# Down-projection sets: VectorE adds the partial products to x straight from PSUM, in place of ScalarE snapshots

A Trainium2 kernel in raw Bass, reviewed for correctness before it was run.

## The reference

~~~python
import jax, jax.numpy as jnp
from jax import lax
import numpy as np
D_MODEL = 1024
BATCH = 1
SEQ = 512
DEPTH = 1
DEC_BATCH = 8
DEC_SEQ = 16
PAST_LEN = 256
CHUNK = 64
D_MIX = D_MODEL
D_CONV = D_MIX // 2
CONV_W = 3
N_HEADS = 8
HEAD_DIM = (D_MIX - D_CONV) // N_HEADS
N_KV_HEADS = 2
GROUP = N_HEADS // N_KV_HEADS
ROT_DIM = HEAD_DIM // 4
ROPE_THETA = 500000.0
N_IDX_HEADS = 8
IDX_DIM = 64
IDX_ROT_DIM = IDX_DIM // 4
TOP_K = 256
Q_BLOCK = 128
D_FF = 2816
EPS = 1e-6
SPLITS = (D_CONV, D_CONV, D_CONV,
          N_HEADS * HEAD_DIM, N_KV_HEADS * HEAD_DIM, N_KV_HEADS * HEAD_DIM,
          N_IDX_HEADS * IDX_DIM, IDX_DIM, N_IDX_HEADS)
D_IN = sum(SPLITS)
SPLIT_POINTS = tuple(int(s) for s in np.cumsum(SPLITS)[:-1])
kernel_name = 'hybrid_conv_dsa_macaron_stream_step'
def rmsnorm(x, g):
    xf = x.astype(jnp.float32)
    y = xf * lax.rsqrt(jnp.mean(xf * xf, axis=-1, keepdims=True) + EPS)
    return (y * g.astype(jnp.float32)).astype(x.dtype)
def swiglu(x, w_gate, w_up, w_down):
    return (jax.nn.silu(x @ w_gate) * (x @ w_up)) @ w_down
def rope_partial(x, pos, rot):
    half = rot // 2
    inv = ROPE_THETA ** (-jnp.arange(half, dtype=jnp.float32) * (2.0 / rot))
    ang = pos.astype(jnp.float32)[:, None] * inv[None, :]
    cos = jnp.cos(ang)[None, :, None, :]
    sin = jnp.sin(ang)[None, :, None, :]
    xr = x[..., :rot].astype(jnp.float32)
    x1, x2 = xr[..., :half], xr[..., half:]
    xr = jnp.concatenate([x1 * cos - x2 * sin, x1 * sin + x2 * cos], axis=-1).astype(x.dtype)
    return jnp.concatenate([xr, x[..., rot:]], axis=-1)
def dsa_attention(q, q_idx, w_idx, k, v, k_idx, q_pos, n_sel):
    B, T = q.shape[0], q.shape[1]
    S = k.shape[1]
    qb = Q_BLOCK if T % Q_BLOCK == 0 else T
    nb = T // qb
    key_pos = jnp.arange(S)
    def blocks(a):
        return jnp.moveaxis(a.reshape((B, nb, qb) + a.shape[2:]), 1, 0)
    def one_block(args):
        qq, qi, wi, pp = args
        limit = (pp // CHUNK + 1) * CHUNK
        adm = key_pos[None, :] < limit[:, None]
        dots = jnp.einsum('bthd,bsd->bths', qi.astype(jnp.float32), k_idx.astype(jnp.float32)) * (IDX_DIM ** -0.5)
        score = jnp.einsum('bths,bth->bts', jax.nn.relu(dots), wi.astype(jnp.float32))
        score = jnp.where(adm[None], score, -jnp.inf)
        _, sel = lax.top_k(score, n_sel)
        valid = sel < limit[None, :, None]
        k_sel = jax.vmap(lambda kb, ib: kb[ib])(k, sel)
        v_sel = jax.vmap(lambda vb, ib: vb[ib])(v, sel)
        qg = qq.reshape(B, qb, N_KV_HEADS, GROUP, HEAD_DIM)
        logits = jnp.einsum('btkgd,btnkd->btkgn', qg, k_sel).astype(jnp.float32) * (HEAD_DIM ** -0.5)
        logits = jnp.where(valid[:, :, None, None, :], logits, -jnp.inf)
        p = jax.nn.softmax(logits, axis=-1).astype(v.dtype)
        o = jnp.einsum('btkgn,btnkd->btkgd', p, v_sel)
        return o.reshape(B, qb, N_HEADS * HEAD_DIM)
    out = lax.map(one_block, (blocks(q), blocks(q_idx), blocks(w_idx), q_pos.reshape(nb, qb)))
    return jnp.moveaxis(out, 0, 1).reshape(B, T, N_HEADS * HEAD_DIM)
def trunk_layer(x, pos, k_past, v_past, idxk_past, conv_prev,
                ffn1_norm, ffn1_w_gate, ffn1_w_up, ffn1_w_down,
                mix_norm, w_in, conv_w, q_norm, k_norm, idx_k_norm, w_out,
                ffn2_norm, ffn2_w_gate, ffn2_w_up, ffn2_w_down):
    B, T, _ = x.shape
    x = x + 0.5 * swiglu(rmsnorm(x, ffn1_norm), ffn1_w_gate, ffn1_w_up, ffn1_w_down)
    h = rmsnorm(x, mix_norm)
    z = h @ w_in
    gb, gc, xv, q, k, v, qi, ki, wi = jnp.split(z, SPLIT_POINTS, axis=-1)
    u = gc * xv
    up = jnp.concatenate([conv_prev.astype(u.dtype), u], axis=1)
    conv = sum(up[:, j:j + T] * conv_w[j] for j in range(CONV_W))
    conv_out = gb * conv
    conv_state = up[:, up.shape[1] - (CONV_W - 1):]
    q = rope_partial(rmsnorm(q.reshape(B, T, N_HEADS, HEAD_DIM), q_norm), pos, ROT_DIM)
    k = rope_partial(rmsnorm(k.reshape(B, T, N_KV_HEADS, HEAD_DIM), k_norm), pos, ROT_DIM)
    v = v.reshape(B, T, N_KV_HEADS, HEAD_DIM)
    qi = rope_partial(qi.reshape(B, T, N_IDX_HEADS, IDX_DIM), pos, IDX_ROT_DIM)
    ki = rope_partial(rmsnorm(ki, idx_k_norm)[:, :, None, :], pos, IDX_ROT_DIM)[:, :, 0]
    wi = wi * (N_IDX_HEADS ** -0.5)
    k_all = jnp.concatenate([k_past.astype(k.dtype), k], axis=1)
    v_all = jnp.concatenate([v_past.astype(v.dtype), v], axis=1)
    ki_all = jnp.concatenate([idxk_past.astype(ki.dtype), ki], axis=1)
    L = k_all.shape[1]
    n_sel = max(1, min(TOP_K, L // 4))
    attn = dsa_attention(q, qi, wi, k_all, v_all, ki_all, pos, n_sel)
    x = x + jnp.concatenate([conv_out, attn], axis=-1) @ w_out
    x = x + 0.5 * swiglu(rmsnorm(x, ffn2_norm), ffn2_w_gate, ffn2_w_up, ffn2_w_down)
    return x, k, v, ki, conv_state
def setup_inputs(seed: int = 0) -> dict:
    key = jax.random.key(seed)
    ks = jax.random.split(key, 24)
    f32 = jnp.float32
    nrm = lambda k, shape, s: jax.random.normal(k, shape, f32) * s
    gain = lambda k, n: 1.0 + nrm(k, (DEPTH, n), 0.02)
    return {
        'x_prompt': nrm(ks[0], (BATCH, SEQ, D_MODEL), 1.0),
        'x_sample': nrm(ks[1], (DEC_BATCH, DEC_SEQ, D_MODEL), 1.0),
        'cache_k': nrm(ks[2], (DEPTH, DEC_BATCH, PAST_LEN, N_KV_HEADS, HEAD_DIM), 1.0),
        'cache_v': nrm(ks[3], (DEPTH, DEC_BATCH, PAST_LEN, N_KV_HEADS, HEAD_DIM), 1.0),
        'cache_idx_k': nrm(ks[4], (DEPTH, DEC_BATCH, PAST_LEN, IDX_DIM), 1.0),
        'state_conv': nrm(ks[5], (DEPTH, DEC_BATCH, CONV_W - 1, D_CONV), 0.5),
        'ffn1_norm': gain(ks[6], D_MODEL),
        'ffn1_w_gate': nrm(ks[7], (DEPTH, D_MODEL, D_FF), D_MODEL ** -0.5),
        'ffn1_w_up': nrm(ks[8], (DEPTH, D_MODEL, D_FF), D_MODEL ** -0.5),
        'ffn1_w_down': nrm(ks[9], (DEPTH, D_FF, D_MODEL), D_FF ** -0.5),
        'mix_norm': gain(ks[10], D_MODEL),
        'w_in': nrm(ks[11], (DEPTH, D_MODEL, D_IN), D_MODEL ** -0.5),
        'conv_w': nrm(ks[12], (DEPTH, CONV_W, D_CONV), CONV_W ** -0.5),
        'q_norm': gain(ks[13], HEAD_DIM),
        'k_norm': gain(ks[14], HEAD_DIM),
        'idx_k_norm': gain(ks[15], IDX_DIM),
        'w_out': nrm(ks[16], (DEPTH, D_MIX, D_MODEL), D_MIX ** -0.5),
        'ffn2_norm': gain(ks[17], D_MODEL),
        'ffn2_w_gate': nrm(ks[18], (DEPTH, D_MODEL, D_FF), D_MODEL ** -0.5),
        'ffn2_w_up': nrm(ks[19], (DEPTH, D_MODEL, D_FF), D_MODEL ** -0.5),
        'ffn2_w_down': nrm(ks[20], (DEPTH, D_FF, D_MODEL), D_FF ** -0.5),
    }
def reference(x_prompt, x_sample, cache_k, cache_v, cache_idx_k, state_conv,
              ffn1_norm, ffn1_w_gate, ffn1_w_up, ffn1_w_down,
              mix_norm, w_in, conv_w, q_norm, k_norm, idx_k_norm, w_out,
              ffn2_norm, ffn2_w_gate, ffn2_w_up, ffn2_w_down):
    Bp, Tp = x_prompt.shape[0], x_prompt.shape[1]
    Bs, Ts = x_sample.shape[0], x_sample.shape[1]
    past = cache_k.shape[2]
    pos_p = jnp.arange(Tp)
    pos_s = past + jnp.arange(Ts)
    dt = x_prompt.dtype
    empty_kv = jnp.zeros((Bp, 0, N_KV_HEADS, HEAD_DIM), dt)
    empty_ik = jnp.zeros((Bp, 0, IDX_DIM), dt)
    zero_conv = jnp.zeros((Bp, CONV_W - 1, D_CONV), dt)
    hp, hs = x_prompt, x_sample
    kp_l, vp_l, ip_l, cp_l, ks_l, vs_l, is_l, cs_l = [], [], [], [], [], [], [], []
    for l in range(DEPTH):
        w = (ffn1_norm[l], ffn1_w_gate[l], ffn1_w_up[l], ffn1_w_down[l],
             mix_norm[l], w_in[l], conv_w[l], q_norm[l], k_norm[l], idx_k_norm[l], w_out[l],
             ffn2_norm[l], ffn2_w_gate[l], ffn2_w_up[l], ffn2_w_down[l])
        hp, kp, vp, ip, cp = trunk_layer(hp, pos_p, empty_kv, empty_kv, empty_ik, zero_conv, *w)
        hs, ks_, vs, is_, cs = trunk_layer(hs, pos_s, cache_k[l], cache_v[l], cache_idx_k[l], state_conv[l], *w)
        kp_l.append(kp); vp_l.append(vp); ip_l.append(ip); cp_l.append(cp)
        ks_l.append(ks_); vs_l.append(vs); is_l.append(is_); cs_l.append(cs)
    k_prompt = jnp.stack(kp_l); v_prompt = jnp.stack(vp_l)
    idx_k_prompt = jnp.stack(ip_l); conv_prompt = jnp.stack(cp_l)
    k_sample = jnp.stack(ks_l); v_sample = jnp.stack(vs_l)
    idx_k_sample = jnp.stack(is_l); conv_sample = jnp.stack(cs_l)
    return (hp, hs, k_prompt, v_prompt, idx_k_prompt, conv_prompt, k_sample, v_sample, idx_k_sample, conv_sample)
_drawn_inputs = setup_inputs
def setup_inputs(seed=0):
    import zlib
    import numpy as np
    out = dict(_drawn_inputs(seed))
    spreads = {}
    factors = {'ffn1_norm': 3.549,
     'q_norm': 25.371,
     'k_norm': 8.607,
     'idx_k_norm': 3.037,
     'ffn2_norm': 8.0}
    for name, (base, spread) in spreads.items():
        noise = np.random.default_rng([zlib.crc32(name.encode()), seed]).standard_normal(out[name].shape)
        drawn = base * np.exp(spread * noise) if base else spread * noise
        out[name] = __import__('jax').numpy.asarray(drawn.astype(out[name].dtype))
    for name, factor in factors.items():
        out[name] = (out[name] * factor).astype(out[name].dtype)
    return out
~~~

## The kernel before

This version passed the check below.

Parts that the change does not touch are left out, as marked.

~~~python
from contextlib import ExitStack
import numpy as np
import concourse.bass as bass
from concourse import mybir
F32 = mybir.dt.float32
F32R = mybir.dt.float32r
BF16 = mybir.dt.bfloat16
ALU = mybir.AluOpType
ACT = mybir.ActivationFunctionType
AX = mybir.AxisListType
P = 128
D = 1024
C = D // P
F = 2816
NF = F // P
SEQ, NB, NT, PAST = 512, 8, 16, 256
TOK = SEQ + NB * NT
TT = TOK // P
HALF = TOK // 2
HD = 64
NG = 4
ROT = 8
KP = 128
KD = 68
PAD = 4
EPS = 1e-6
SD = PAST + P
TAKEN = -3.4e38
NEVER = -3.0e38
OFF = -1.0e30
MASKED = 1.0e30
BIG = 3.0e38
GU = NF
PLAIN = 4
PAIRS = (NF - PLAIN) // 2
SETS = 2 * PAIRS
TAIL = 16
REST_ORDER = ((0, 1, 2), (2, 0, 1))
REST, DSETS = 6, 8
DN = REST + DSETS
ALL_SETS = SETS + DSETS
Q4 = 4 * P
UF = GU + DN
OPERAND_ORDER = (tuple(range(7)), (1, 3, 2, 0, 4, 5, 6), (0, 4, 1, 2, 3, 5, 6))
U_TOK, U_CONV, U_OUT, U_FFN2 = UF, UF + 6, UF + 12, UF + 16
TOK_N = (420, 420, 512)
NJ = TT * len(TOK_N)
TOK_BANKS = (0, 1, 2, 3, 4, 5, 0, 1, 2, 3, 7, 0, 1, 2, 3)
X_PARTS = ((0, 1), (1, 2), (2, 4), (4, 6), (6, 8))
WARM_UP = 16
NPROJ, NOUT = 12, 8
def trunk(nc, xt, gu1, dn1, gu2, dn2, wtok, wconv, wout, small, gains, kcache, vcache, ikcache,
          conv_past, tables, bf_tables, x_keep, y_out, k_out, v_out, ik_out, conv_out):
    with ExitStack() as ctx:
        def sb(name, shape, dt=F32):
            return ctx.enter_context(nc.sbuf_tensor(name, shape, dt))
        def sem(name):
            return ctx.enter_context(nc.semaphore(name))
        ps = ctx.enter_context(nc.psum_tensor("ps", [P, 8, 512], F32))
        with ExitStack() as operands_scope:
            xr = operands_scope.enter_context(nc.sbuf_tensor("xr", [P, C, TOK], F32R))
        x = sb("x", [P, C, TOK])
        with ExitStack() as operands_scope:
            xh = operands_scope.enter_context(nc.sbuf_tensor("xh", [P, C, TOK], F32R))
            xl = operands_scope.enter_context(nc.sbuf_tensor("xl", [P, C, TOK], F32R))
            ht = operands_scope.enter_context(nc.sbuf_tensor("ht", [P, 6 * TOK], F32R))
# ... lines 67 to 94 left out
        with ExitStack() as ffn_scope:
            fs = lambda name, shape, dt=F32: ffn_scope.enter_context(nc.sbuf_tensor(name, shape, dt))
            with ExitStack() as sums_scope:
                xd = sums_scope.enter_context(nc.sbuf_tensor("xd", [P, 5, 2, 2 * TOK], F32))
            xs = fs("xs", [P, 5, 2, 2 * TOK], F32R)
            sums = fs("sums", [P, 2 * Q4])
            with ExitStack() as quart_scope:
                quart_r = quart_scope.enter_context(nc.sbuf_tensor("quart_r", [P, 4, HALF], F32R))
# ... lines 103 to 165 left out
        down_done = sem("down_done")
        prod_done = sem("prod_done")
        snap_ready = sem("snap_ready")
        sum_ready = sem("sum_ready")
        set_hi = sem("set_hi")
        set_lo = sem("set_lo")
        out_ready = sem("out_ready")
        quart_tanh = sem("quart_tanh")
        gated = sem("gated")
        pair_hid = sem("pair_hid")
        xn_ready = sem("xn_ready")
        xt_ready = sem("xt_ready")
        xo_hi = sem("xo_hi")
        xo_lo = sem("xo_lo")
        x_kept = sem("x_kept")
        x_back = [sem("x_back0"), sem("x_back1")]
        xh_ready = sem("xh_ready")
        xl_ready = sem("xl_ready")
        sq_ready = sem("sq_ready")
        sq_added = sem("sq_added")
        colsum_done = sem("colsum_done")
        var_ready = sem("var_ready")
        rstd_ready = sem("rstd_ready")
        diag_ready = sem("diag_ready")
        bcast_done = sem("bcast_done")
        rbc_ready = sem("rbc_ready")
        glu_g_ready = sem("glu_g_ready")
        glu_free = sem("glu_free")
        tanh_ready = sem("tanh_ready")
        glu_m_ready = sem("glu_m_ready")
        hid_ready = sem("hid_ready")
        hh_ready = sem("hh_ready")
        hl_ready = sem("hl_ready")
        rest_added = sem("rest_added")
        snap_added = sem("snap_added")
        set_added = sem("set_added")
        tok_job = sem("tok_job")
        tok_evac = sem("tok_evac")
        proj_job = sem("proj_job")
        proj_evac = sem("proj_evac")
        bank_full = {b: sem(f"bank{b}_full") for b in range(4, 8)}
        bank_free = {b: sem(f"bank{b}_free") for b in range(4, 8)}
        ikc_in = sem("ikc_in")
        kc_in = sem("kc_in")
        vc_in = sem("vc_in")
        dchain = sem("vector_chain")
        pchain = sem("gpsimd_chain")
        ki_ss_ready = sem("ki_ss_ready")
        k_ss_ready = sem("k_ss_ready")
        q_ss_ready = sem("q_ss_ready")
        head_rs_ready = sem("head_rs_ready")
        q_squared = sem("q_squared")
        ki_ready = sem("ki_ready")
        qi_ready = sem("qi_ready")
        k_ready = sem("k_ready")
        q_ready = sem("q_ready")
        wfold_ready = sem("wfold_ready")
        relu_used = sem("relu_used")
        dec_relu_used = sem("dec_relu_used")
        score_fill = sem("score_fill")
        mask0_ready = sem("mask0_ready")
        mask_ready = sem("mask_ready")
        conv_done = sem("conv_done")
        cvh_ready = sem("cvh_ready")
        cvl_ready = sem("cvl_ready")
        max_ready = sem("max_ready")
        p_ready = sem("p_ready")
        p_sample_ready = sem("p_sample_ready")
# ... lines 234 to 241 left out
        WITHOUT_PART = (12, 20, 28, 36)
        DOT_TILES = (3, 2)
        ATT_TILES = (3, 4, 2, 1, 0)
        ITEMS = [(t, n) for t in ATT_TILES for n in range(8)]
# ... lines 246 to 274 left out
        PROJ_SPLITS = {0: U_CONV + 5, item_of(9): U_OUT}
        QUARTERS = {14 + q: (U_OUT + 1, q) for q in range(4)}
        QUARTERS |= {item_of(15) + 1 + n: (U_OUT + 2, q) for q, n in enumerate((0, 1, 2, 6))}
        CONV_QUARTERS = (0, 1, 3, 5)
        TOK_OUTS = (2, 4, 6, 7)
        ROUNDS = {4: {0: 1, 1: 2, 2: 2, 3: 1, 4: 2, 5: 1},
                  2: {5: 1, 6: 2, 7: 1, 10: 1, 11: 1, 12: 1, 13: 1},
                  1: {n: 1 for n in (0, 1, 2, 3, 4, 5, 6, 7, 14, 15, 16, 17, 18, 19, 20, 21)}}
        CONV_SPLITS = {8: (0, 1), 9: (2, 3)}
# ... lines 284 to 356 left out
        X_SOURCE = (quadrant(0, 0), quadrant(1, 0),
# ... lines 358 to 360 left out
        H_SOURCE = (None,
# ... lines 362 to 366 left out
        RING = (0, 1, 2, 3, 4, 6, 5)
        W_PARTS = ((0, 2), (2, 4), (6, 7), (4, 6))
# ... lines 369 to 376 left out
        def wait_chunk(eng, k, c):
            if c % 2:
                eng.wait_ge(set_added, DSETS * k + 4 + c // 2 + 1)
            else:
                eng.wait_ge(out_ready, 3 * (ALL_SETS * k + SETS + 4 + c // 2) + 3)
        def pair_block(p):
            return (TAIL + PLAIN + 2 * p) % NF
# ... lines 384 to 387 left out
        def _(sp):
# ... lines 389 to 392 left out
            def ffn(k, gu, dn, kept):
# ... lines 394 to 409 left out
                with sp.Fori(1, PLAIN // 2 + 1) as i:
                    for s in range(2):
                        load(base + 2 * i + s, s, gu[2 * i + s], 2048)
                sp.wait_ge(set_lo, 3 * ALL_SETS * k + 3)
                with sp.Fori(PLAIN // 2 + 1, GU // 2) as i:
                    for s in range(2):
# ... lines 416 to 448 left out
            for c in range(C - 1):
                wait_chunk(sp, 1, c)
                sp.dma_start(y_out[:, c, :], x[:, c, :]).then_inc(y_stored, 16)
            sp.dma_start(y_out[:, C - 1, HALF:TOK], x[:, C - 1, HALF:TOK]).then_inc(y_stored, 16)
            wait_chunk(sp, 1, C - 1)
            sp.dma_start(y_out[:, C - 1, 0:HALF], x[:, C - 1, 0:HALF]).then_inc(y_stored, 16)
            sp.wait_ge(kv_stored, 64)
            sp.wait_ge(y_stored, 16 * (C + 1))
        @block.tensor
        def _(pe):
# ... lines 459 to 518 left out
            def set_unit(k, p, slot, first=False):
                g = ALL_SETS * k + 2 * p + slot
                U = U_FFN2 * k + PLAIN + 2 * p + slot
# ... lines 522 to 527 left out
                else:
                    pe.wait_ge(pair_hid, 4 * (PAIRS * k + p))
                product(slot, 0, True, 0, last=False).then_inc(prod_done, 1)
                if first:
                    pe.wait_ge(xo_lo, 21 * k + 2)
                product(slot, 1, True, 1).then_inc(prod_done, 1)
                pe.wait_ge(set_lo, 3 * g + 2)
                pe.wait_ge(snap_ready, 3 * g + 1)
                if first:
                    pe.wait_ge(xo_lo, 21 * k + 3)
                product(slot, 2, False, 0, last=False).then_inc(prod_done, 1)
                if first:
                    pe.wait_ge(xo_lo, 21 * k + 4)
                product(slot, 3, True, 2, last=False).then_inc(prod_done, 1)
                pe.wait_ge(lo_ready, U + 1)
                pe.wait_ge(snap_ready, 3 * g + 2)
                if first:
                    pe.wait_ge(xo_lo, 21 * k + 5)
                product(slot, 4, False, 0, last=False).then_inc(prod_done, 1)
                pe.wait_ge(set_lo, 3 * g + 3)
                pe.wait_ge(snap_ready, 3 * g + 3)
                if first:
                    pe.wait_ge(xo_lo, 21 * k + 6)
                product(slot, 5, False, 2).then_inc(prod_done, 1)
                pe.wait_ge(out_ready, 3 * g + 2)
                if first:
                    pe.wait_ge(xo_lo, 21 * k + 7)
                product(slot, 6, False, 0).then_inc(unit_done, 1)
            def down_set(k, q):
# ... lines 557 to 565 left out
                else:
                    pe.wait_ge(set_added, DSETS * k + q - 1)
                pe.wait_ge(set_lo, 3 * g + 1)
                wait_operand(0)
                product(slot, 0, True, 0, last=False, phase=phase).then_inc(prod_done, 1)
                wait_operand(1)
                product(slot, 1, True, 1, phase=phase).then_inc(prod_done, 1)
                pe.wait_ge(set_lo, 3 * g + 2)
                pe.wait_ge(snap_ready, 3 * g + 1)
                wait_operand(2)
                product(slot, 2, False, 0, last=False, phase=phase).then_inc(prod_done, 1)
                if q == 0:
                    pe.wait_ge(rest_added, C * k + 4 + 2)
                wait_operand(3)
                product(slot, 3, True, 2, last=False, phase=phase).then_inc(prod_done, 1)
                pe.wait_ge(lo_ready, U + 1)
                pe.wait_ge(snap_ready, 3 * g + 2)
                wait_operand(4)
                product(slot, 4, False, 0, last=False, phase=phase).then_inc(prod_done, 1)
                pe.wait_ge(set_lo, 3 * g + 3)
                pe.wait_ge(snap_ready, 3 * g + 3)
                wait_operand(5)
                product(slot, 5, False, 2, phase=phase).then_inc(prod_done, 1)
                pe.wait_ge(out_ready, 3 * g + 2)
                wait_operand(6)
                product(slot, 6, False, 0, phase=phase).then_inc(unit_done, 1)
# ... lines 592 to 661 left out
            def tok_part(g, half, t, i):
                U, J = U_TOK + 2 * g + half, TT * g + t
# ... lines 664 to 711 left out
            def proj_part(b, c):
                U = U_CONV + b // 2 if b < NPROJ else U_OUT + (b - NPROJ) // 4
# ... lines 714 to 796 left out
            for t in range(TT):
                pe.wait_ge(set_added, DSETS if TOK_BANKS[t] >= 4 else DSETS - 1)
                tok_half(0, 0, t)
            pe.wait_ge(xh_ready, 2 * C)
            pe.wait_ge(xl_ready, 2 * C)
            pe.wait_ge(lo_ready, U_TOK + 2)
            pe.wait_ge(set_added, DSETS)
            for t in range(TT):
                tok_half(0, 1, t)
# ... lines 806 to 892 left out
        def _(act):
            def copy(out, in_, scale=1.0):
                return nc.scalar.activation(out, in_, ACT.Copy, scale=scale)
            def split_hi(U, k, slot, n):
                act.wait_ge(raw_in[slot], 16 * (k + slot))
                copy(wh[:, slot, 0:n], raw[:, slot, 0:n]).then_inc(hi_ready, 1)
            def operand_hi(stage, c):
                copy(xh[:, c, :], x[:, c, :], scale=gain(stage, c)).then_inc(xh_ready, 1)
            def square(stage, c):
                if stage and c == 0:
# ... lines 903 to 907 left out
            def rstd_out(stage):
                act.wait_ge(bcast_done, stage + 1)
                copy(rbc[:, :], ps[:, 6:8, :].rearrange("p a b -> p (a b)")[:, 0:TOK]).then_inc(rbc_ready, 1)
            def mixer_hi(U):
                wait_unit_used(act, U - 2)
                split_hi(U, U // 2, U % 2, unit_n(U))
            def quarter_hi_of(U, q):
                if q == 0:
                    wait_unit_used(act, U - 2)
                    act.wait_ge(raw_in[U % 2], 16 * (U // 2 + U % 2))
                copy(quarter(wh, U, q), quarter(raw, U, q)).then_inc(quarter_hi if q < 3 else hi_ready, 1)
            def ffn(k):
                base = U_FFN2 * k
                if k == 0:
                    act.wait_ge(small_in, 16)
                for c in range(C):
# ... lines 924 to 934 left out
                    if k == 0 and c in (0, 1, 4, 5):
                        i = (0, 1, None, None, 2, 3)[c]
                        act.wait_ge(part_in[i], 16)
                        copy(first_part(wh, i), first_part(raw, i)).then_inc(part_hi if i < 3 else hi_ready, 1)
                if k:
                    mixer_hi(base + 1)
# ... lines 941 to 952 left out
                def operand_out(i, sem_, count):
                    act.wait_ge(sem_, count)
                    copy(operand(i, 0), X_SOURCE[i]).then_inc(xo_hi, 1)
                def set_hi_of(p, slot, part):
                    g, h = ALL_SETS * k + 2 * p + slot, base // 2 + PLAIN // 2 + p
                    if part == 0:
                        act.wait_ge(raw_in[slot], 16 * (h + slot))
                    else:
                        act.wait_ge(sum_ready, 4 * g + (None, 3, 4, 2)[part])
                    copy(ring(wh_flat, part), set_source(slot, part))\
                        .then_inc(hi_ready if part == 3 else set_hi, 1)
                def snapshot(p, slot, i):
                    g = ALL_SETS * k + 2 * p + slot
                    act.wait_ge(prod_done, 6 * g + (1, 3, 4)[i])
                    if not (isinstance(g, int) and g == 0):
                        act.wait_ge(out_ready, 3 * g - (2, 0, 1)[i])
                    copy(snap[:, i, :], ps[:, 4 * slot + (0, 0, 2)[i], 0:HALF]).then_inc(snap_ready, 1)
                def quarter_tanh(p, i, block):
                    if i < 3:
                        act.wait_ge(out_ready, 3 * (ALL_SETS * k + 2 * p) + i + 1)
                        src = hid[:, bass.ds(block * TOK + (0, TOK + HALF, HALF)[i], HALF)]
                    else:
                        act.wait_ge(unit_done, first + PLAIN + 2 * p + 1)
                        src = ps[:, 0, 0:HALF]
                    nc.scalar.activation(quart[:, i, :], src, ACT.Tanh, scale=0.5).then_inc(quart_tanh, 1)
                def period(p, slot, block, ahead=True, early=False):
                    g = ALL_SETS * k + 2 * p + slot
                    gate = slot == 0
                    np_, ns = (p, 1) if gate else (p + 1, 0)
                    if not early:
                        snapshot(p, slot, 0)
                    if ahead:
                        act.wait_ge(prod_done, 6 * g + 2)
                        set_hi_of(np_, ns, 0)
                    else:
                        rest_hi(0)
                        act.wait_ge(prod_done, 6 * g + 2)
                        split_hi(None, (base + GU) // 2, 0, 1024)
                    if gate:
                        quarter_tanh(p, 0, block)
                    if not early:
                        snapshot(p, slot, 1)
                        snapshot(p, slot, 2)
                    if ahead:
                        act.wait_ge(prod_done, 6 * g + 4)
                        set_hi_of(np_, ns, 1)
                    if gate:
                        quarter_tanh(p, 1, block)
                    if ahead:
                        act.wait_ge(prod_done, 6 * g + 6)
                        set_hi_of(np_, ns, 2)
                    if gate:
                        quarter_tanh(p, 2, block)
                        quarter_tanh(p, 3, block)
                    act.wait_ge(unit_done, first + PLAIN + 2 * p + slot + 1)
                    if ahead:
                        set_hi_of(np_, ns, 3)
                    else:
                        split_hi(None, (base + GU) // 2, 1, 1024)
                def rest_hi(n):
                    copy(rest_operand(n, 0), rest_blocks(n)).then_inc(hh_ready, 1)
                def hid_operand_hi(phase, i):
                    copy(operand(i, 0, phase), H_SOURCE[phase][i]).then_inc(xo_hi, 1)
                def down_set_hi(q, part):
                    g, U, slot = ALL_SETS * k + SETS + q, base + GU + REST + q, q % 2
                    if part == 0:
                        act.wait_ge(raw_in[slot], 16 * (U // 2 + slot))
                    else:
                        act.wait_ge(sum_ready, 4 * g + (None, 3, 4, 2)[part])
                    copy(ring(wh_flat, part), set_source(slot, part))\
                        .then_inc(hi_ready if part == 3 else set_hi, 1)
                def down_snapshot(q, i):
                    g = ALL_SETS * k + SETS + q
                    act.wait_ge(prod_done, 6 * g + (1, 3, 4)[i])
                    act.wait_ge(out_ready, 3 * g - (2, 0, 1)[i])
                    copy(snap[:, i, :], ps[:, 4 * (q % 2) + (0, 0, 2)[i], 0:HALF]).then_inc(snap_ready, 1)
                def down_period(q):
                    g, ahead = ALL_SETS * k + SETS + q, q + 1 < DSETS
                    if q == 4:
                        hid_operand_hi(2, 5)
                    down_snapshot(q, 0)
                    if q == 4:
                        hid_operand_hi(2, 6)
                    if q == 0:
                        hid_operand_hi(2, 0)
                    if ahead:
                        act.wait_ge(prod_done, 6 * g + 2)
                        down_set_hi(q + 1, 0)
                    if q == 0:
                        act.wait_ge(xt_ready, 12 * k + 9)
                        hid_operand_hi(2, 4)
                    if q == 3:
                        hid_operand_hi(2, 1)
                    down_snapshot(q, 1)
                    if q == 3:
                        act.wait_ge(xt_ready, 12 * k + 12)
                        hid_operand_hi(2, 2)
                    down_snapshot(q, 2)
                    if ahead:
                        down_set_hi(q + 1, 1)
                    elif k == 0:
                        mixer_hi(U_TOK)
                    if q == 3:
                        hid_operand_hi(2, 3)
                    if k == 0 and q == 5:
                        act.wait_ge(xo_lo, operand_no(k, 2, 6))
                    if k == 0 and q > 4:
                        for c in (2 * q - 10, 2 * q - 9):
                            wait_chunk(act, 0, c)
                            operand_hi(1, c)
                            square(1, c)
                    if ahead:
                        act.wait_ge(prod_done, 6 * g + 6)
                        down_set_hi(q + 1, 2)
                    act.wait_ge(unit_done, first + GU + REST + q + 1)
                    if ahead:
                        down_set_hi(q + 1, 3)
                    elif k == 0:
                        mixer_hi(U_TOK + 1)
                act.wait_ge(unit_done, first + 1)
                split_hi(None, base // 2 + 1, 0, 2048)
                plain_tanh(0)
                operand_out(0, xn_ready, C * (k + 1))
                act.wait_ge(unit_done, first + 2)
                split_hi(None, base // 2 + 1, 1, 2048)
                plain_tanh(1)
                operand_out(1, xn_ready, C * (k + 1))
                operand_out(2, xt_ready, 12 * k + 2)
                operand_out(3, xt_ready, 12 * k + 2)
                act.wait_ge(unit_done, first + 3)
                set_hi_of(0, 0, 0)
# ... lines 1084 to 1101 left out
                period(PAIRS - 1, 0, pair_block(PAIRS - 1))
                period(PAIRS - 1, 1, pair_block(PAIRS - 1), ahead=False)
                for n in (1, 2):
                    rest_hi(n)
# ... lines 1106 to 1138 left out
            def turned_out(job, dst, n, scale=1.0):
# ... lines 1140 to 1143 left out
                elif len(dst.shape) == 4:
                    src = src.rearrange("p (j b t) -> p j b t", j=n, b=NB)
                copy(dst, src, scale=scale).then_inc(bank_free[bank(job)], 1)
            def relu_out(t, h, n):
                job = ("dot", t, h)
# ... lines 1149 to 1168 left out
            def weights_out(n):
# ... lines 1170 to 1172 left out
                if n >= 2:
                    act.wait_ge(pv_done, n - 1)
                copy(wt[:, n % 2, 0:width[t]], ps[:, 6, 0:width[t]]).then_inc(bank_free[6], 1)
            def conv_hi(i):
                act.wait_ge(conv_done, i + 1)
                copy(xh[:, i, :], conv_o[:, i, :]).then_inc(cvh_ready, 1)
            def attended_hi(i):
                t = ATT_TILES[i]
                if t == 4:
                    act.wait_ge(pv_done, 8 * (i + 1))
                else:
                    wait_bank_full(act, ("att", t))
                copy(attended(xh, t), turned_bank(t)).then_inc(att_h_ready, 1)
            load_x(act, 0)
            act.dma_start(sm[:, :], small).then_inc(small_in, 16)
# ... lines 1188 to 1191 left out
            for c in range(6, C):
                wait_chunk(act, 0, c)
                operand_hi(1, c)
                square(1, c)
            act.wait_ge(set_added, DSETS)
            for r in (0, HD):
                act.dma_start(ikct[r:r + HD, :, :], ikcache).then_inc(ikc_in, 16)
# ... lines 1199 to 1267 left out
        def _(dve):
# ... lines 1269 to 1315 left out
            def ffn(k):
# ... lines 1317 to 1352 left out
                def plain_hid(u):
                    e, h = PLAIN * k + u, hid[:, (TAIL + u) * TOK:(TAIL + u + 1) * TOK]
                    dve.wait_ge(tanh_ready, e + 1)
                    dve.scalar_tensor_tensor(out=h, in0=glu_t[:, :], scalar=1.0, in1=h,
                                             op0=ALU.add, op1=ALU.mult).then_inc(glu_m_ready, 1)
                    dve.wait_ge(glu_free, e + 1)
                    dve.wait_ge(glu_m_ready, e + 1)
# ... lines 1360 to 1378 left out
                def set_sums(p, slot):
# ... lines 1380 to 1383 left out
                    if not (isinstance(g, int) and g == 0):
                        dve.wait_ge(set_lo, 3 * g - 1)
                    dve.tensor_tensor(s1, a[2], a[3], ALU.add).then_inc(sum_ready, 1)
                    dve.tensor_tensor(a[2], a[0], a[2], ALU.subtract).then_inc(sum_ready, 1)
                    dve.wait_ge(sum_ready, 4 * g + 1)
# ... lines 1389 to 1396 left out
                def out_of(p, slot, i, block):
                    g = ALL_SETS * k + 2 * p + slot
                    dve.wait_ge(prod_done, 6 * g + (2, 5, 6)[i])
                    dve.wait_ge(snap_ready, 3 * g + (1, 3, 2)[i])
                    if slot:
                        dve.wait_ge(gated, 4 * (PAIRS * k + p) + i + 1)
                    dve.tensor_tensor(quart[:, i, :] if slot else hid_at(block, i),
                                      ps[:, 4 * slot + (1, 0, 2)[i], 0:HALF], snap[:, (0, 2, 1)[i], :], ALU.add)\
                        .then_inc(out_ready, 1)
                def gate_or_mul(p, slot, i, block):
                    g, h = ALL_SETS * k + 2 * p + slot, hid_at(block, i)
# ... lines 1408 to 1410 left out
                    else:
                        dve.wait_ge(out_ready, 3 * g + i + 1)
                    if slot == 0:
                        dve.wait_ge(quart_tanh, 4 * (PAIRS * k + p) + i + 1)
# ... lines 1415 to 1417 left out
                    else:
                        dve.wait_ge(gated, 4 * (PAIRS * k + p) + i + 1)
                        dve.tensor_tensor(h, fourth if i == 3 else quart[:, i, :], h, ALU.mult)\
                            .then_inc(pair_hid, 1)
                def period(p, slot, block, ahead=True, early=False, second=False):
                    np_, ns = (p, 1) if slot == 0 else (p + 1, 0)
                    if ahead and not early:
# ... lines 1425 to 1440 left out
                    if second:
                        out_of(p, slot, 1, block)
                    if ahead:
                        set_rest(np_, ns, 1)
                    if not early and not second:
# ... lines 1446 to 1448 left out
                    gate_or_mul(p, slot, 1, block)
                    if ahead:
                        set_rest(np_, ns, 2)
                    gate_or_mul(p, slot, 2, block)
                    gate_or_mul(p, slot, 3, block)
                    if second:
                        plain_hid(3)
                    if ahead:
                        set_rest(np_, ns, 3)
                    else:
                        split_lo(base + GU + 2, 1, 1024)
                def rest_lo(n):
                    dve.wait_ge(hh_ready, 3 * k + n + 1)
                    dve.tensor_tensor(rest_operand(n, 1), rest_blocks(n), rest_operand(n, 0).bitcast(F32),
                                      ALU.subtract).then_inc(hl_ready, 1)
                def hid_operand_lo(phase, i):
                    dve.wait_ge(xo_hi, operand_no(k, phase, i))
                    dve.tensor_tensor(operand(i, 1, phase), H_SOURCE[phase][i],
                                      operand(i, 0, phase).bitcast(F32), ALU.subtract).then_inc(xo_lo, 1)
                def down_set_lo(q, part):
                    g, slot = ALL_SETS * k + SETS + q, q % 2
                    if part == 3:
                        dve.wait_ge(hi_ready, base + GU + REST + q + 1)
                    else:
                        dve.wait_ge(set_hi, 3 * g + part + 1)
                    dve.tensor_tensor(ring(wl_flat, part), set_source(slot, part),
                                      ring(wh_flat, part).bitcast(F32), ALU.subtract)\
                        .then_inc(lo_ready if part == 3 else set_lo, 1)
                def down_sums(q):
                    g, U, slot = ALL_SETS * k + SETS + q, base + GU + REST + q, q % 2
                    a = [raw[:, slot, Q4 * n:Q4 * (n + 1)] for n in range(4)]
                    s2, s1 = sums[:, 0:Q4], sums[:, Q4:2 * Q4]
                    dve.wait_ge(raw_in[slot], 16 * (U // 2 + slot))
                    dve.wait_ge(set_lo, 3 * g - 1)
                    dve.tensor_tensor(s1, a[2], a[3], ALU.add).then_inc(sum_ready, 1)
                    dve.tensor_tensor(a[2], a[0], a[2], ALU.subtract).then_inc(sum_ready, 1)
                    dve.wait_ge(sum_ready, 4 * g + 1)
                    dve.tensor_tensor(s2, s1, a[0], ALU.subtract).then_inc(sum_ready, 1)
                def down_last_sum(q):
                    g, a = ALL_SETS * k + SETS + q, raw[:, q % 2, Q4:2 * Q4]
                    dve.wait_ge(set_lo, 3 * g + 1)
                    dve.wait_ge(sum_ready, 4 * g + 3)
                    dve.tensor_tensor(a, a, sums[:, 0:Q4], ALU.subtract).then_inc(sum_ready, 1)
                def x_part_of(q, i):
                    c, half = 2 * (q % 4) + (0, 1, 0, 1)[i], (0, 1, 1, 0)[i]
                    return x[:, c, HALF * half:HALF * (half + 1)]
                def wait_x_added(q):
                    if q < 4:
                        dve.wait_ge(rest_added, C * k + 2 * q + 2)
                    else:
                        dve.wait_ge(set_added, DSETS * k + q - 3)
                def add_snap(q, i):
                    dve.wait_ge(snap_ready, 3 * (ALL_SETS * k + SETS + q) + (1, 3, 2)[i])
                    wait_x_added(q)
                    dve.scalar_tensor_tensor(out=x_part_of(q, i), in0=snap[:, (0, 2, 1)[i], :], scalar=0.25,
                                             in1=x_part_of(q, i), op0=ALU.mult, op1=ALU.add)\
                        .then_inc(snap_added, 1)
                def add_bank(q, i):
                    g = ALL_SETS * k + SETS + q
                    if i < 3:
                        dve.wait_ge(prod_done, 6 * g + (2, 5, 6)[i])
                        dve.wait_ge(snap_added, 3 * (DSETS * k + q) + (1, 3, 2)[i])
                    else:
                        dve.wait_ge(unit_done, first + GU + REST + q + 1)
                        wait_x_added(q)
                    dve.scalar_tensor_tensor(out=x_part_of(q, i), in0=ps[:, 4 * (q % 2) + (1, 0, 2, 0)[i], 0:HALF],
                                             scalar=0.25, in1=x_part_of(q, i), op0=ALU.mult, op1=ALU.add)\
                        .then_inc(set_added if i == 3 else out_ready, 1)
                def down_period(q):
                    ahead = q + 1 < DSETS
                    if ahead:
                        down_sums(q + 1)
                    add_snap(q, 0)
                    add_bank(q, 0)
                    if q == 4:
                        hid_operand_lo(2, 5)
                        hid_operand_lo(2, 6)
                    if q == 0:
                        hid_operand_lo(2, 0)
                    if ahead and q != 4:
                        down_set_lo(q + 1, 0)
                        down_last_sum(q + 1)
                    if q == 1:
                        dve.wait_ge(xt_ready, 12 * k + 10)
                        dve.wait_ge(xo_lo, operand_no(k, 2, 0))
                        token_sum(H_SOURCE[2][2], hid_quadrant(2, 1, 1), H_SOURCE[2][3])
                    if q == 3:
                        hid_operand_lo(2, 1)
                    add_snap(q, 2)
                    add_snap(q, 1)
                    add_bank(q, 1)
                    if q == 4:
                        down_set_lo(q + 1, 0)
                        down_last_sum(q + 1)
                    if q == 0:
                        hid_operand_lo(2, 4)
                    if q == 3:
                        hid_operand_lo(2, 2)
                    if ahead:
                        down_set_lo(q + 1, 1)
                    elif k == 0:
                        mixer_lo(U_TOK)
                    if q == 2:
                        dve.wait_ge(xt_ready, 12 * k + 11)
                        dve.wait_ge(xo_lo, operand_no(k, 2, 4))
                        token_sum(H_SOURCE[2][6], hid_quadrant(2, 1, 0), H_SOURCE[2][2])
                    if q == 3:
                        hid_operand_lo(2, 3)
                    add_bank(q, 2)
                    if k == 0 and q in (5, 6):
                        for c in (2 * q - 10, 2 * q - 9):
                            operand_lo(1, c)
                            if c:
                                add_squares(1, c)
                    if ahead:
                        down_set_lo(q + 1, 2)
                    add_bank(q, 3)
                    if ahead:
                        down_set_lo(q + 1, 3)
                    elif k == 0:
                        mixer_lo(U_TOK + 1)
                if k:
                    dve.wait_ge(x_kept, 16 * C)
                for c in range(4):
                    normalised(c)
                plain_out(0, 0)
                split_lo(base + 3, 0, 2048)
# ... lines 1576 to 1683 left out
            def mean_of_squares(n, at, ss_ready):
                ss = head_ss[:, at:at + TT * n]
                dve.tensor_scalar(ss, ss, 1.0 / HD, EPS, ALU.mult, ALU.add).then_inc(ss_ready, 1)
            def head_scale(z, n, at, g, rs_count):
                dve.wait_ge(head_rs_ready, rs_count)
# ... lines 1689 to 1745 left out
            def masked_min(n):
# ... lines 1747 to 1757 left out
                dve.tensor_tensor_reduce(weights(n)[:, 0:width[t]], negated, masks[t], 1.0, BIG,
                                         ALU.add, ALU.min, low).then_inc(bank_free[bank(job)], 1)
            def normalise(n):
                t, m = ITEMS[n]
# ... lines 1762 to 1912 left out
        def _(pool):
# ... lines 1914 to 1928 left out
            norm_factors(1)
            pool.wait_ge(set_added, DSETS)
            pool.memset(scores[4][:, SD:SD + PAD], -NEVER).then_inc(score_fill, 1)
            link(pool.memset(conv_u[:, 0:2], 0.0))
# ... lines 1933 to 1986 left out
def lay_out(i):
# ... lines 1988 to 2015 left out
    return {
# ... lines 2017 to 2024 left out
        "small": np.concatenate([norms, conv_w, np.tile(gains[0], 2)[:, None], q_columns()], axis=1),
# ... lines 2026 to 2032 left out
OUTS = {"y_out": (P, C, TOK), "k_out": (P, TT, P), "v_out": (P, TT, P), "ik_out": (P, TT, HD),
        "conv_out": (P, 4, NB + 1, 2)}
def build(nc, arrays):
    args = {n: nc.dram_tensor(n, v.shape, mybir.dt.from_np(v.dtype), kind="ExternalInput").ap()
            for n, v in arrays.items()}
    args |= {n: nc.dram_tensor(n, s, F32, kind="ExternalOutput").ap() for n, s in OUTS.items()}
    args["x_keep"] = nc.dram_tensor("x_keep", (P, C, TOK), F32, kind="Internal").ap()
# ... lines 2040 to 2057 left out
~~~

## The change

In the down projection, ScalarE used to copy three intermediate PSUM sums of every set into `snap`, and VectorE then added those copies to x. The new `add_early` lets VectorE add each partial sum to x directly from its bank as soon as the product is done, and it raises `snap_ready` to release the bank to TensorE. This takes three ScalarE copies out of every down set and drops the `snap_added` semaphore. The VectorE order in `down_period` is rearranged so that the early adds free the banks promptly.

~~~diff
--- before.py
+++ after.py
@@ -196,9 +196,8 @@
         hid_ready = sem("hid_ready")
         hh_ready = sem("hh_ready")
         hl_ready = sem("hl_ready")
         rest_added = sem("rest_added")
-        snap_added = sem("snap_added")
         set_added = sem("set_added")
         tok_job = sem("tok_job")
         tok_evac = sem("tok_evac")
         proj_job = sem("proj_job")
@@ -1020,18 +1019,12 @@
                     else:
                         act.wait_ge(sum_ready, 4 * g + (None, 3, 4, 2)[part])
                     copy(ring(wh_flat, part), set_source(slot, part))\
                         .then_inc(hi_ready if part == 3 else set_hi, 1)
-                def down_snapshot(q, i):
-                    g = ALL_SETS * k + SETS + q
-                    act.wait_ge(prod_done, 6 * g + (1, 3, 4)[i])
-                    act.wait_ge(out_ready, 3 * g - (2, 0, 1)[i])
-                    copy(snap[:, i, :], ps[:, 4 * (q % 2) + (0, 0, 2)[i], 0:HALF]).then_inc(snap_ready, 1)
                 def down_period(q):
                     g, ahead = ALL_SETS * k + SETS + q, q + 1 < DSETS
                     if q == 4:
                         hid_operand_hi(2, 5)
-                    down_snapshot(q, 0)
                     if q == 4:
                         hid_operand_hi(2, 6)
                     if q == 0:
                         hid_operand_hi(2, 0)
@@ -1042,13 +1035,11 @@
                         act.wait_ge(xt_ready, 12 * k + 9)
                         hid_operand_hi(2, 4)
                     if q == 3:
                         hid_operand_hi(2, 1)
-                    down_snapshot(q, 1)
                     if q == 3:
                         act.wait_ge(xt_ready, 12 * k + 12)
                         hid_operand_hi(2, 2)
-                    down_snapshot(q, 2)
                     if ahead:
                         down_set_hi(q + 1, 1)
                     elif k == 0:
                         mixer_hi(U_TOK)
@@ -1496,51 +1487,51 @@
                     if q < 4:
                         dve.wait_ge(rest_added, C * k + 2 * q + 2)
                     else:
                         dve.wait_ge(set_added, DSETS * k + q - 3)
-                def add_snap(q, i):
-                    dve.wait_ge(snap_ready, 3 * (ALL_SETS * k + SETS + q) + (1, 3, 2)[i])
+                def add_early(q, i):
+                    g, n = ALL_SETS * k + SETS + q, (0, 2, 1)[i]
+                    dve.wait_ge(prod_done, 6 * g + (1, 3, 4)[n])
                     wait_x_added(q)
-                    dve.scalar_tensor_tensor(out=x_part_of(q, i), in0=snap[:, (0, 2, 1)[i], :], scalar=0.25,
-                                             in1=x_part_of(q, i), op0=ALU.mult, op1=ALU.add)\
-                        .then_inc(snap_added, 1)
+                    dve.scalar_tensor_tensor(out=x_part_of(q, i), in0=ps[:, 4 * (q % 2) + (0, 0, 2)[n], 0:HALF],
+                                             scalar=0.25, in1=x_part_of(q, i), op0=ALU.mult, op1=ALU.add)\
+                        .then_inc(snap_ready, 1)
                 def add_bank(q, i):
                     g = ALL_SETS * k + SETS + q
                     if i < 3:
                         dve.wait_ge(prod_done, 6 * g + (2, 5, 6)[i])
-                        dve.wait_ge(snap_added, 3 * (DSETS * k + q) + (1, 3, 2)[i])
+                        dve.wait_ge(snap_ready, 3 * g + (1, 3, 2)[i])
                     else:
                         dve.wait_ge(unit_done, first + GU + REST + q + 1)
                         wait_x_added(q)
                     dve.scalar_tensor_tensor(out=x_part_of(q, i), in0=ps[:, 4 * (q % 2) + (1, 0, 2, 0)[i], 0:HALF],
                                              scalar=0.25, in1=x_part_of(q, i), op0=ALU.mult, op1=ALU.add)\
                         .then_inc(set_added if i == 3 else out_ready, 1)
                 def down_period(q):
                     ahead = q + 1 < DSETS
+                    add_early(q, 0)
                     if ahead:
                         down_sums(q + 1)
-                    add_snap(q, 0)
                     add_bank(q, 0)
                     if q == 4:
                         hid_operand_lo(2, 5)
-                        hid_operand_lo(2, 6)
                     if q == 0:
                         hid_operand_lo(2, 0)
-                    if ahead and q != 4:
+                    add_early(q, 2)
+                    if ahead:
                         down_set_lo(q + 1, 0)
+                    if q == 4:
+                        hid_operand_lo(2, 6)
+                    add_early(q, 1)
+                    if ahead:
                         down_last_sum(q + 1)
                     if q == 1:
                         dve.wait_ge(xt_ready, 12 * k + 10)
                         dve.wait_ge(xo_lo, operand_no(k, 2, 0))
                         token_sum(H_SOURCE[2][2], hid_quadrant(2, 1, 1), H_SOURCE[2][3])
                     if q == 3:
                         hid_operand_lo(2, 1)
-                    add_snap(q, 2)
-                    add_snap(q, 1)
                     add_bank(q, 1)
-                    if q == 4:
-                        down_set_lo(q + 1, 0)
-                        down_last_sum(q + 1)
                     if q == 0:
                         hid_operand_lo(2, 4)
                     if q == 3:
                         hid_operand_lo(2, 2)
~~~

## The check

The check is the build for the chip, then a run in the instruction-level simulator with its race detector on. The run must end, and the outputs must be finite and agree with the reference within bounds. The ways it can end:

A. it passes
B. a data race: two accesses to the same memory (SBUF, PSUM or DRAM) that nothing orders, a PSUM bank conflict among them
C. a semaphore race: a wait that different increments can meet, or an increment or clear that is not ordered with a wait and can change what the wait sees
D. deadlock or hang: instructions wait on each other for ever, whether the build finds the cycle, the simulator stops, or the run times out
E. NaN or inf turns up in an output or on the way
F. wrong values: finite, but they differ from the reference by more than the check allows
G. a read of memory that was never written or still holds another tile's data, or an access out of bounds
H. the build refuses the kernel: no space, an operand or instruction that the hardware rules do not allow, or a check of the builder such as low-precision accumulation
I. the chip stops the program with an error

## The review, before the run

Constants: PAIRS = 9, SETS = 18, ALL_SETS = 26. With k = 0 the down sets are g = 18..25, and `prod_done` goes from 6g+1 to 6g+6 within a set.

**PSUM banks: safe.**
- `add_early(q, 0)` reads bank 0 after 6g+1, while product 1 writes bank 1. Product 2 waits for `snap_ready` 3g+1.
- `add_early(q, 2)` has n = 1 and reads bank 0 after 6g+3, while product 3 writes bank 2. Product 4 waits for 3g+2.
- `add_early(q, 1)` has n = 2 and reads bank 2 after 6g+4, while product 4 writes bank 0. Product 5 waits for 3g+3.
- The call order 0, 2, 1 matches the counts (1, 3, 2) that `add_bank` waits for. No bank is read and written together, as the Trainium skill's "PSUM — Partial Sum Buffer" requires.

**x: safe.** `add_bank` waits for `snap_ready` before it reads the part that `add_early` wrote. `wait_x_added` still covers the earlier rest or set q-4 writes. This matters because VectorE order alone does not protect a read after write (the Trainium skill, "VectorE: DVE Perf Modes").

**`snap_ready` with two writers: ordered.** VectorE waits for 3g+3 in `out_of` for the last gate/up set before its own first increment. For k = 1, the first ScalarE snapshot waits for `prod_done` 6·26+1. That lies behind product 5 of the last down set, which itself waited for 3g+3.

**Deadlock: none found.** - Of this set, `add_early(q, 0)` needs only product 0, whose weights were split before this period. `down_set_lo(q + 1, 0)` needs ScalarE after 6g+2, which needs no later VectorE work. At q = 4, the lo half of operand 5 is issued before `add_early(q, 1)` releases product 5.

**`wl`: safe.** `down_set_lo(q + 1, 1)` follows `add_early(q, 1)`, which waited for 6g+4.

**`wh`: least trust.** `ring(wh_flat, part)` takes no slot, so consecutive sets reuse one ring. `W_PARTS` and `RING` put part 1 at positions 2 and 3, the hi weights of products 2 and 3. The gate/up `period` guards this reuse explicitly: `act.wait_ge(prod_done, 6 * g + 4)` and then `set_hi_of(np_, ns, 1)`. `down_period` never had that line. Its guard was the wait inside `down_snapshot(q, 2)`, namely `(1, 3, 4)[2]`, or 6g+4. The change deletes that call and puts nothing in its place.

Take q = 1, g = 19. ScalarE waits for `prod_done` 116 (6g+2), writes part 0, then runs `down_set_hi(2, 1)`. Its only further wait is `sum_ready` 4·20+3 = 83. VectorE raises that in `down_sums(2)`, whose latest product wait is 115, from `add_early(1, 0)`. Its `raw_in` and `set_lo` waits do not depend on products 2 and 3 of this set. So ScalarE may overwrite the hi weights while TensorE still reads them for products 2 and 3 of set 19 (117 and 118). ScalarE no longer has the three copies to slow it, so a real overlap is likely.

The same loss appears in other places:
- At q = 7, k = 0, `ahead` is false, so no `prod_done` wait remains before `mixer_hi(U_TOK)`. Besides its `raw_in` wait, it waits only for unit U_TOK-2 = 34, which is set 6. It then writes `wh[:, 0, 0:n]`, starting at ring position 0, while set 7 (unit 35) may not have finished product 0.
- At q = 3, `hid_operand_hi(2, 2)` and `hid_operand_hi(2, 3)` followed snapshots that waited for 6g+3 and 6g+4. If phase 2 reuses the phase 1 buffers for these operands, they are exposed too.

**Other checks.** Shapes and the 0.25 scale are unchanged, and each `scalar_tensor_tensor` takes one PSUM input. No visible use of `snap_added` remains. Values would also be damaged, but an unordered write against a read is what the detector sees first.

Chances: A 2%, B 91%, C 2%, D 1%, E 0.5%, F 2%, G 0.5%, H 0.5%, I 0.5%.
Forecast: B

## The result

The version failed with a data race.

~~~text
RaceCondition: Single-core race (core 0)
WRITE(wh) without proper synchronization with prior op READ(wh) which is PE instruction #2233, but this WRITE is only synchronized with PE instructions through #2231.
Prior Instruction I-1526 :  PE Matmult out=[dt.float32@ps_set:[[4096, 128], [1, 320]]] in=[dt.float32r@xs_set+6400:[[12800, 128], [1, 320]], dt.float32r@wh_set+1024:[[4096, 128], [1, 128]]] start_tensor_calc=False stop_tensor_calc=False tile_size=(128, 128) tile_position=(0, 0) 
Current Instruction I-6651 : ACT Activation wait:S[sum_ready]>=79 out=[dt.float32r@wh_set+1024:[[4096, 128], [1, 1024]]] in=[dt.float32@sums_set:[[1024, 128], [1, 1024]], 0, 1, 0] func=ActivationFunctionType.Copy  update:S[set_hi]++1
~~~

## The repair

A later version passed the same check. Against the failing version:

~~~diff
--- before.py
+++ after.py
@@ -1032,19 +1032,21 @@
                         act.wait_ge(prod_done, 6 * g + 2)
                         down_set_hi(q + 1, 0)
                     if q == 0:
                         act.wait_ge(xt_ready, 12 * k + 9)
                         hid_operand_hi(2, 4)
                     if q == 3:
                         hid_operand_hi(2, 1)
                     if q == 3:
                         act.wait_ge(xt_ready, 12 * k + 12)
+                        act.wait_ge(prod_done, 6 * g + 3)
                         hid_operand_hi(2, 2)
+                    act.wait_ge(prod_done, 6 * g + 4)
                     if ahead:
                         down_set_hi(q + 1, 1)
                     elif k == 0:
                         mixer_hi(U_TOK)
                     if q == 3:
                         hid_operand_hi(2, 3)
                     if k == 0 and q == 5:
                         act.wait_ge(xo_lo, operand_no(k, 2, 6))
                     if k == 0 and q > 4:
~~~

## Why

**Which write.** The message names an ACT `Copy` that waits for `sum_ready` 79. In `down_set_hi` part 1 waits for `4 * g + 3`, so g = 19. With ALL_SETS = 26 and SETS = 18, that is set q = 1 of k = 0, so the call is `down_set_hi(q + 1, 1)` in `down_period(0)`. Gate/up sets of k = 0 reach at most 4·17+3 = 71 in this wait, and k = 1 starts at g = 26, so no other call fits. The write covers 1024 columns of `wh` from 1024. Part 1 of `W_PARTS` is `(2, 4)` and Q4 is 512, which gives the same range.

**Which read.** The matmul reads `wh_set+1024`, accumulates (`start_tensor_calc=False`) and writes bank 0 with 320 columns. That fits `product(slot, 2, False, 0, ...)` of set 0: ring position 2, slot 0, HALF = 320. The body of `product` is left out, so this is read from the addresses.

**Why nothing orders them.** Set 0 has g = 18.
- Before the write, ScalarE waits for `prod_done` 6·18+2 = 110, the end of product 1.
- It then writes part 0, waits for `xt_ready`, copies operand 4 and waits for `sum_ready` 79.
- VectorE raises 79 with the third sum of `down_sums(1)`. Its latest product wait is `add_early(0, 0)` at 109, and `set_lo` 56 adds nothing about product 2. The code that raises `raw_in` and `xt_ready` is left out; the tool message shows that they did not order this write after the read either.
- Among its waits, product 2 has `snap_ready` 55, which the same `add_early(0, 0)` raises just before those sums.

So the write is ordered only after product 1, while products 2 and 3 (111 and 112) still use positions 2 and 3. "Only synchronized with PE instructions through #2231" fits that, though how the tool numbers instructions is not shown.

**Where the order was lost.** The earlier version called `down_snapshot(q, 1)` and `down_snapshot(q, 2)` ahead of this write. The second contained `act.wait_ge(prod_done, 6 * g + (1, 3, 4)[i])`, which is 6g+4 for i = 2. ScalarE no longer needed that wait for a PSUM read, but it also guarded `wh`. The copy and this guard were deleted together.

**The repair.** `act.wait_ge(prod_done, 6 * g + 4)` before `if ahead:` removes the reported fault. It holds part 1 until products 2 and 3 have finished, as the gate/up `period` does. It stands outside the `if`, so it also comes before `mixer_hi(U_TOK)` at q = 7, which writes from the start of `wh` slot 0, and before `hid_operand_hi(2, 3)` at q = 3. It restores a real order and does not merely silence the check.

`act.wait_ge(prod_done, 6 * g + 3)` at q = 3 has nothing to do with the reported pair. It restores, before `hid_operand_hi(2, 2)`, the `prod_done` wait that `down_snapshot(q, 1)` used to give.

**Not settled.**
- Only the first race was reported. Whether the 6g+3 line was needed, and whether q = 7 would have been reported, is not run.
- The 6g+1 wait that stood before `hid_operand_hi(2, 0)` and `hid_operand_hi(2, 6)` was also deleted, and so were the three `out_ready` waits of `down_snapshot`. The repair restores none of these and passed, so their loss raised no error. The storage of `operand` is left out.

## On a chip

It would be a real hazard on a chip: TensorE could load part of the next set's hi weights for products 2 and 3 and give wrong sums in x, with no error raised by the code. The Trainium skill, "Trainium Architecture — The Big Picture", says the engines run in parallel and that unsynchronised access to the same memory is a real hazard. Whether the two overlap in time on hardware is not run.

## The review in hindsight

The forecast B was right, and so was the place. The deciding step was to ask what else the deleted calls had ordered: "Its guard was the wait inside `down_snapshot(q, 2)`, namely `(1, 3, 4)[2]`, or 6g+4. The change deletes that call and puts nothing in its place." Comparing `down_period` with the gate/up `period`, which keeps that wait as its own line, made the gap visible.

The worked example used q = 1 with `sum_ready` 83. The tool reported the same call one period earlier, q = 0 with 79, so the mechanism and the line are the same.

The review also named the q = 7 write and `hid_operand_hi(2, 2)` and `(2, 3)`, and the repair's two waits cover all of them. A gap is real: it did not list the lost 6g+1 wait before `hid_operand_hi(2, 0)` and `hid_operand_hi(2, 6)`, nor the lost `out_ready` waits. The repaired version passed without them, so the omission did not change the outcome.

## What to carry to other kernels

When an instruction moves from one engine to another, its waits leave the old engine's queue, and later reads and writes on that queue no longer get any order from them unless another wait on that queue carries it. For each deleted wait, list the later reads and writes on that engine and look for another wait that orders each one after the last conflicting access to its buffer. Here `snap_ready` was carried over correctly, but the deleted `prod_done` wait also protected the `wh` ring. A sibling routine that states such a guard on its own line can show what the shortened routine may still need.
